# First raw-Bass version of the whole two-layer network: conformer convolution, stick-breaking attention, PEER expert routing and the layer norms, on five engines with hand-placed semaphores

A Trainium2 kernel in raw Bass, reviewed for correctness before it was run.

## The reference

~~~python
import math
import jax, jax.numpy as jnp
from jax import lax
import numpy as np
D_MODEL = 2048
BATCH = 1
SEQ = 256
DEPTH = 2
CHUNK = 64
N_A = DEPTH // 2
N_B = DEPTH - N_A
CONV_WIDTH = 31
SB_HEADS = 16
SB_HEAD_DIM = D_MODEL // SB_HEADS
Q_BLOCK = 128
PEER_HEADS = 8
N_KEYS = 128
N_EXPERTS = N_KEYS * N_KEYS
PEER_TOPK = 16
D_QUERY = 256
D_QHALF = D_QUERY // 2
TOKEN_BLOCK = 128
ALPHA = (2.0 * DEPTH) ** 0.25
DEEPNORM_BETA = (8.0 * DEPTH) ** -0.25
LN_EPS = 1e-5
kernel_name = "yoco_conformer_stickbreaking_peer"
def layer_norm(x, g, b):
    xf = x.astype(jnp.float32)
    mu = jnp.mean(xf, axis=-1, keepdims=True)
    var = jnp.mean(jnp.square(xf - mu), axis=-1, keepdims=True)
    y = (xf - mu) * lax.rsqrt(var + LN_EPS)
    return (y * g + b).astype(x.dtype)
def conformer_conv(x, w_in, b_in, w_dw, b_dw, ln_g, ln_b, w_out, b_out):
    h = x @ w_in + b_in
    a, gate = jnp.split(h, 2, axis=-1)
    h = a * jax.nn.sigmoid(gate)
    h = lax.conv_general_dilated(
        h, w_dw.astype(h.dtype), window_strides=(1,), padding=[(CONV_WIDTH - 1, 0)],
        dimension_numbers=("NWC", "WIO", "NWC"), feature_group_count=D_MODEL) + b_dw
    h = layer_norm(h, ln_g, ln_b)
    h = jax.nn.swish(h)
    return h @ w_out + b_out
def split_heads(t):
    b, s, _ = t.shape
    return t.reshape(b, s, SB_HEADS, SB_HEAD_DIM).transpose(0, 2, 1, 3)
def stick_breaking_attention(q, k, v):
    seq = q.shape[2]
    scale = SB_HEAD_DIM ** -0.5
    outs = []
    for blk in range(seq // Q_BLOCK):
        t0, t1 = blk * Q_BLOCK, (blk + 1) * Q_BLOCK
        qb = q[:, :, t0:t1]
        kb = k[:, :, :t1]
        vb = v[:, :, :t1]
        z = jnp.einsum("bhtd,bhsd->bhts", qb, kb,
                       preferred_element_type=jnp.float32) * scale
        t_idx = t0 + jnp.arange(Q_BLOCK)[:, None]
        s_idx = jnp.arange(t1)[None, :]
        mask = s_idx < t_idx
        log_one_minus = jnp.where(mask, jax.nn.log_sigmoid(-z), 0.0)
        log_rest = lax.cumsum(log_one_minus, axis=3, reverse=True) - log_one_minus
        att = jnp.where(mask, jnp.exp(jax.nn.log_sigmoid(z) + log_rest), 0.0)
        outs.append(jnp.einsum("bhts,bhsd->bhtd", att.astype(vb.dtype), vb))
    return jnp.concatenate(outs, axis=2)
def peer(x, w_q, sub_keys, u_tab, v_tab):
    b, s, d = x.shape
    n_tok = b * s
    xt = x.reshape(n_tok, d)
    q = (xt @ w_q).reshape(n_tok, PEER_HEADS, 2, D_QHALF)
    sc = jnp.einsum("thcd,hckd->thck", q, sub_keys,
                    preferred_element_type=jnp.float32)
    top_s, top_i = lax.top_k(sc, PEER_TOPK)
    cand_s = (top_s[:, :, 0, :, None] + top_s[:, :, 1, None, :]).reshape(
        n_tok, PEER_HEADS, PEER_TOPK * PEER_TOPK)
    cand_e = (top_i[:, :, 0, :, None] * N_KEYS + top_i[:, :, 1, None, :]).reshape(
        n_tok, PEER_HEADS, PEER_TOPK * PEER_TOPK)
    best_s, best_j = lax.top_k(cand_s, PEER_TOPK)
    experts = jnp.take_along_axis(cand_e, best_j, axis=-1)
    gates = jax.nn.softmax(best_s, axis=-1).astype(x.dtype)
    n_blk = n_tok // TOKEN_BLOCK
    def block_fn(args):
        xb, eb, gb = args
        u = u_tab[eb]
        h = jnp.einsum("thkd,td->thk", u, xb)
        coef = gb * jax.nn.gelu(h, approximate=False)
        return jnp.einsum("thk,thkd->td", coef, v_tab[eb])
    out = lax.map(block_fn, (xt.reshape(n_blk, TOKEN_BLOCK, d),
                             experts.reshape(n_blk, TOKEN_BLOCK, PEER_HEADS, PEER_TOPK),
                             gates.reshape(n_blk, TOKEN_BLOCK, PEER_HEADS, PEER_TOPK)))
    return out.reshape(b, s, d)
def setup_inputs(seed: int = 0) -> dict:
    key = jax.random.key(seed)
    ks = jax.random.split(key, 20)
    D = D_MODEL
    f32 = jnp.float32
    nrm = lambda k, shape, scale: jax.random.normal(k, shape, f32) * scale
    return {
        "x": jax.random.normal(ks[0], (BATCH, SEQ, D), f32),
        "conv_w_in": nrm(ks[1], (N_A, D, 2 * D), D ** -0.5),
        "conv_b_in": nrm(ks[2], (N_A, 2 * D), 0.02),
        "conv_w_dw": nrm(ks[3], (N_A, CONV_WIDTH, 1, D), CONV_WIDTH ** -0.5),
        "conv_b_dw": nrm(ks[4], (N_A, D), 0.02),
        "conv_ln_g": 1.0 + nrm(ks[5], (N_A, D), 0.02),
        "conv_ln_b": nrm(ks[6], (N_A, D), 0.02),
        "conv_w_out": nrm(ks[7], (N_A, D, D), D ** -0.5 * DEEPNORM_BETA),
        "conv_b_out": nrm(ks[8], (N_A, D), 0.02),
        "attn_w_kv": jnp.concatenate([
            nrm(ks[9], (D, D), D ** -0.5),
            nrm(ks[10], (D, D), D ** -0.5 * DEEPNORM_BETA)], axis=1),
        "attn_w_q": nrm(ks[11], (N_B, D, D), D ** -0.5),
        "attn_w_o": nrm(ks[12], (N_B, D, D), D ** -0.5 * DEEPNORM_BETA),
        "peer_w_q": nrm(ks[13], (DEPTH, D, PEER_HEADS * D_QUERY), D ** -0.5),
        "peer_sub_keys": nrm(ks[14], (DEPTH, PEER_HEADS, 2, N_KEYS, D_QHALF), D_QHALF ** -0.5),
        "peer_u": nrm(ks[15], (DEPTH, N_EXPERTS, D), D ** -0.5),
        "peer_v": nrm(ks[16], (DEPTH, N_EXPERTS, D), DEEPNORM_BETA),
        "ln_g": 1.0 + nrm(ks[17], (DEPTH, 2, D), 0.02),
        "ln_b": nrm(ks[18], (DEPTH, 2, D), 0.02),
    }
def reference(x, conv_w_in, conv_b_in, conv_w_dw, conv_b_dw, conv_ln_g, conv_ln_b,
              conv_w_out, conv_b_out, attn_w_kv, attn_w_q, attn_w_o,
              peer_w_q, peer_sub_keys, peer_u, peer_v, ln_g, ln_b):
    k_shared = None
    v_shared = None
    for i in range(DEPTH):
        if i < N_A:
            y = conformer_conv(x, conv_w_in[i], conv_b_in[i], conv_w_dw[i], conv_b_dw[i],
                               conv_ln_g[i], conv_ln_b[i], conv_w_out[i], conv_b_out[i])
        else:
            j = i - N_A
            q = split_heads(x @ attn_w_q[j])
            o = stick_breaking_attention(q, k_shared, v_shared)
            b, _, s, _ = o.shape
            y = o.transpose(0, 2, 1, 3).reshape(b, s, D_MODEL) @ attn_w_o[j]
        x = layer_norm(ALPHA * x + y, ln_g[i, 0], ln_b[i, 0])
        x = layer_norm(ALPHA * x + peer(x, peer_w_q[i], peer_sub_keys[i], peer_u[i], peer_v[i]),
                       ln_g[i, 1], ln_b[i, 1])
        if i == N_A - 1:
            kv = x @ attn_w_kv
            k_part, v_part = jnp.split(kv, 2, axis=-1)
            k_shared = split_heads(k_part)
            v_shared = split_heads(v_part)
    return x
_drawn_inputs = setup_inputs
def setup_inputs(seed=0):
    import zlib
    import numpy as np
    out = dict(_drawn_inputs(seed))
    spreads = {}
    factors = {}
    for name, (base, spread) in spreads.items():
        noise = np.random.default_rng([zlib.crc32(name.encode()), seed]).standard_normal(out[name].shape)
        drawn = base * np.exp(spread * noise) if base else spread * noise
        out[name] = __import__('jax').numpy.asarray(drawn.astype(out[name].dtype))
    for name, factor in factors.items():
        out[name] = (out[name] * factor).astype(out[name].dtype)
    return out
~~~

## The kernel

A first version; none has passed the check yet.

The kernel runs the whole two-layer model in one program in fp32. SP streams weight panels through a four-slot ring, PE projects into PSUM banks, and ACT and DVE evacuate and normalise. The same ring later holds expert rows that Pool gathers by index. One `work` tensor is shared by the phases through fixed-offset views, so that everything fits in SBUF. Residuals and the weighted sum of expert rows are accumulated in PSUM with scaled-identity and diagonal matmuls.

~~~python
from contextlib import ExitStack
import concourse.bass as bass
from concourse import mybir
F32 = mybir.dt.float32
U32 = mybir.dt.uint32
ALU = mybir.AluOpType
ACT = mybir.ActivationFunctionType
AX_X = mybir.AxisListType.X
P = 128
LN_EPS = 1e-5
TOPK = 16
RING = 4
LN_STEPS = 10
ROUTE_LOGITS = 122
ROUTE_INDEX = 135
ROUTE_STEPS = 138
def build(nc, x, conv_w_in, conv_b_in, conv_w_dw, conv_b_dw, conv_ln_g, conv_ln_b, conv_w_out, conv_b_out,
          attn_w_kv, attn_w_q, attn_w_o, peer_w_q, peer_sub_keys, peer_u, peer_v, ln_g, ln_b, out):
    _, S, D = x.shape
    KC = D // P
    TB = S // P
    W = conv_w_dw.shape[1]
    PAD = W - 1
    HEADS = D // P
    LAYERS, PH, _, NKEY, DQ = peer_sub_keys.shape
    HC = PH * 2
    NEXP = peer_u.shape[1]
    SLOTS = PH * TOPK
    GROUPS = SLOTS // RING
    ALPHA = (2.0 * LAYERS) ** 0.25
    SCALE = float(P) ** -0.5
    Q = D // 512
    PANELS = 8
    assert TB == 2 and KC == 16 and Q == 4 and NKEY == P and DQ == P and HC == KC
    P_OUT, P_WQ = 2 * PANELS, [3 * PANELS, 8 * PANELS]
    P_K, P_V, P_Q, P_O = 4 * PANELS, 5 * PANELS, 6 * PANELS, 7 * PANELS
    with ExitStack() as ctx:
        def sb(name, shape, dt=F32):
            return ctx.enter_context(nc.sbuf_tensor(name, shape, dt))
        def sem(name):
            return ctx.enter_context(nc.semaphore(name))
        ps = ctx.enter_context(nc.psum_tensor("ps", [P, 8, 512], F32))
        x_tok = sb("x_tok", [P, TB, D])
        x_chan = sb("x_chan", [P, KC, S])
        ring = sb("ring", [P, RING, 2 * D])
        ln_rows = sb("ln_rows", [P, 2, D])
        ident = sb("ident", [P, P])
        alpha_ident = sb("alpha_ident", [P, P])
        ones = sb("ones", [P, P])
        mean_ones = sb("mean_ones", [P, P])
        tri = sb("tri", [P, P])
        causal = sb("causal", [P, P])
        iota_i = sb("iota_i", [P, TOPK], mybir.dt.int32)
        iota_f = sb("iota_f", [P, TOPK])
        NB_IN = 2 * KC
        vec = sb("vec", [P, NB_IN + 3 * KC])
        taps = sb("taps", [P, W * KC])
        stats = sb("stats", [P, TB, Q, 6])
        mv = sb("mv", [P, TB, 2])
        lnv = sb("lnv", [P, TB, 4])
        index = sb("index", [P, TB, SLOTS], U32)
        gate = sb("gate", [P, TB, SLOTS])
        index_now = sb("index_now", [P, 2, RING], U32)
        h_now = sb("h_now", [P, RING])
        gelu_now = sb("gelu_now", [P, RING])
        coef_now = sb("coef_now", [P, RING])
        diag = sb("diag", [P, RING, P])
        key_s = sb("key_s", [P, HC, TOPK])
        key_i = sb("key_i", [P, HC, TOPK], U32)
        key_f = sb("key_f", [P, HC, TOPK])
        best_s = sb("best_s", [P, PH, TOPK])
        logits = sb("logits", [P, PH, TOPK])
        best_j = sb("best_j", [P, PH, TOPK], U32)
        row_j = sb("row_j", [P, 2, SLOTS], U32)
        row_f = sb("row_f", [P, 2, SLOTS])
        row_e = sb("row_e", [P, 2, SLOTS])
        gsum = sb("gsum", [P, 2, PH])
        work = sb("work", [P, 19500])
        def view(at, *shape):
            n = 1
            for d in shape:
                n *= d
            v = work[:, at:at + n]
            if len(shape) == 2:
                return v.rearrange("p (a b) -> p a b", a=shape[0])
            if len(shape) == 3:
                return v.rearrange("p (a b c) -> p a b c", a=shape[0], b=shape[1])
            return v
        conv = view(0, KC, S)
        squares = view(4096, KC, S)
        sig = view(8192, 2, S)
        hpad = view(8704, 2, PAD + S)
        acc_c = view(9300, 2, S)
        tap_c = view(9820, 2, W)
        ch_rstd = view(9900, 2, S)
        vec_raw = view(10500, P)
        taps_raw = view(10700, 4, P)
        bias_row = view(11300, D)
        q_chan = view(0, HC, S)
        score = view(4096, TB, HC * NKEY)
        pair_s = view(8192, PH, TOPK * TOPK)
        hot = view(10240, SLOTS, TOPK)
        sk_raw = view(13400, HC, P)
        sk_t = view(15448, HC, P)
        k_t = view(0, HEADS, S)
        v_tok = view(4096, TB, D)
        q_t = view(8192, HEADS, S)
        o_t = view(12288, HEADS, S)
        AW = S + P
        zc = view(16384, 2, AW)
        soft_a = view(16384 + 2 * AW, 2, AW)
        soft_b = view(16384 + 4 * AW, 2, AW)
        att = view(16384 + 6 * AW, 2, AW)
        consts = sem("consts")
        x_loaded, vec_loaded, bias_loaded = sem("x_loaded"), sem("vec_loaded"), sem("bias_loaded")
        rows_loaded, sk_loaded, stored = sem("rows_loaded"), sem("sk_loaded"), sem("stored")
        panel = [sem(f"panel{i}") for i in range(RING)]
        u_row = [sem(f"u_row{i}") for i in range(RING)]
        v_row = [sem(f"v_row{i}") for i in range(RING)]
        vec_t, vec_taken = sem("vec_t"), sem("vec_taken")
        xt_ready, xt_taken = sem("xt_ready"), sem("xt_taken")
        proj = sem("proj")
        chunk_taken = sem("chunk_taken")
        sig_ready = sem("sig_ready")
        glu_done = sem("glu_done")
        conv_steps = sem("conv_steps")
        ch_stat, ch_steps, ch_act = sem("ch_stat"), sem("ch_steps"), sem("ch_act")
        ln_steps = [sem(f"ln_steps{i}") for i in range(4)]
        ln_act = [sem(f"ln_act{i}") for i in range(4)]
        sk_ready, sk_taken = sem("sk_ready"), sem("sk_taken")
        score_ready, score_taken = sem("score_ready"), sem("score_taken")
        route = [sem(f"route{i}") for i in range(LAYERS)]
        route_exp = sem("route_exp")
        index_copied, pool_tick = sem("index_copied"), sem("pool_tick")
        u_used = sem("u_used")
        v_used = sem("v_used")
        gelu_done, coef_done, diag_done = sem("gelu_done"), sem("coef_done"), sem("diag_done")
        act_tick = sem("act_tick")
        v_taken = sem("v_taken")
        z_ready, rest_ready, o_ready = sem("z_ready"), sem("rest_ready"), sem("o_ready")
        z_abs, z_soft, z_logit, att_masked = sem("z_abs"), sem("z_soft"), sem("z_logit"), sem("att_masked")
        z_copied, z_log, att_exp, o_copied = sem("z_copied"), sem("z_log"), sem("att_exp"), sem("o_copied")
        u_tab = peer_u.rearrange("l e d -> (l e) d")
        v_tab = peer_v.rearrange("l e d -> (l e) d")
        def panel_chan(slot):
            return ring[:, slot, :].rearrange("p (c n) -> p c n", c=KC)
        def panel_tok(slot):
            return ring[:, slot, :].rearrange("p (c n) -> p c n", c=2)
        def row_tile(kind, i):
            return ring[:, 2 * kind + i // 2, (i % 2) * D:(i % 2 + 1) * D]
        def bank_cols(tb):
            return ps[:, Q * tb:Q * tb + Q, :].rearrange("p a b -> p (a b)")
        block = ctx.enter_context(nc.Block())
        @block.sync
        def _(sp):
            for tb in range(TB):
                sp.dma_start(x_tok[:, tb, :], x[0, tb * P:(tb + 1) * P, :]).then_inc(x_loaded, 16)
            def by_columns(w):
                return w.rearrange("(c p) n -> p c n", p=P)
            def load_chan(w, n, col, wait):
                if wait:
                    sp.wait_ge(proj, 2 * (n - RING + 1))
                sp.dma_start(panel_chan(n % RING), by_columns(w)[:, :, col:col + 256]).then_inc(panel[n % RING], 16)
            def load_tok(w, n, p):
                sp.wait_ge(proj, 2 * (n - RING + 1))
                sp.dma_start(panel_tok(n % RING), by_columns(w)[:, 2 * p:2 * p + 2, :]).then_inc(panel[n % RING], 16)
            def load_rows(n):
                if n:
                    sp.wait_ge(ln_steps[n - 1], TB * LN_STEPS)
                for i, w in enumerate((ln_g, ln_b)):
                    sp.dma_start(ln_rows[:, i, :], w[n // 2, n % 2:n % 2 + 1, :].partition_broadcast(P)) \
                      .then_inc(rows_loaded, 16)
            def load_keys(layer):
                sp.dma_start(sk_raw, peer_sub_keys[layer].rearrange("h c k d -> k (h c) d")).then_inc(sk_loaded, 16)
            w_in = conv_w_in[0]
            for n in range(RING):
                load_chan(w_in, n, (n % 2) * D + (n // 2) * 256, False)
                if n == 0:
                    sp.dma_start(vec_raw[0:NB_IN, :], conv_b_in.rearrange("l (r p) -> (l r) p", p=P)).then_inc(vec_loaded, 16)
                    for i, w in enumerate((conv_b_dw, conv_ln_g, conv_ln_b)):
                        at = NB_IN + i * KC
                        sp.dma_start(vec_raw[at:at + KC, :], w.rearrange("l (r p) -> (l r) p", p=P)).then_inc(vec_loaded, 16)
                    taps_by_row = conv_w_dw.rearrange("l w o (c p) -> (l w o c) p", p=P)
                    RT = W * KC // 4
                    sp.dma_start(taps_raw[0:RT, :, :], taps_by_row.rearrange("(r q) p -> q r p", q=RT)).then_inc(vec_loaded, 16)
            load_rows(0)
            sp.dma_start(bias_row[0:1, :], conv_b_out).then_inc(bias_loaded, 16)
            load_keys(0)
            with sp.Fori(1, 2 * PANELS // RING) as i:
                for s in range(RING):
                    sp.wait_ge(proj, 2 * RING * i + (2 * s - 2 * RING + 2))
                    sp.dma_start(panel_chan(s), by_columns(w_in)[:, :, bass.ds(i * 512 + ((s % 2) * D + (s // 2) * 256), 256)]) \
                      .then_inc(panel[s], 16)
            for p in range(PANELS):
                load_tok(conv_w_out[0], P_OUT + p, p)
            for p in range(PANELS):
                load_chan(peer_w_q[0], P_WQ[0] + p, p * 256, True)
            load_rows(1)
            for p in range(PANELS):
                if p == 0:
                    sp.wait_ge(u_used, RING + TB * SLOTS)
                if p == 2:
                    sp.wait_ge(v_used, RING + TB * SLOTS)
                load_chan(attn_w_kv, P_K + p, p * 256, True)
            load_rows(2)
            for p in range(PANELS):
                sp.wait_ge(proj, 2 * (P_V + p - RING + 1))
                sp.dma_start(panel_tok(p % RING), by_columns(attn_w_kv)[:, 2 * p:2 * p + 2, D:2 * D]).then_inc(panel[p % RING], 16)
            for p in range(PANELS):
                load_chan(attn_w_q[0], P_Q + p, p * 256, True)
            for p in range(PANELS):
                load_tok(attn_w_o[0], P_O + p, p)
                if p == RING - 1:
                    sp.wait_ge(o_copied, HEADS)
                    load_keys(1)
            for p in range(PANELS):
                load_chan(peer_w_q[1], P_WQ[1] + p, p * 256, True)
            load_rows(3)
            for tb in range(TB):
                sp.wait_ge(ln_steps[3], LN_STEPS * (tb + 1))
                sp.dma_start(out[0, tb * P:(tb + 1) * P, :], x_tok[:, tb, :]).then_inc(stored, 16)
            sp.wait_ge(stored, 16 * TB)
        @block.gpsimd
        def _(pool):
            pool.memset(ones[:, :], 1.0).then_inc(consts, 1)
            pool.memset(mean_ones[:, :], 1.0 / D).then_inc(consts, 1)
            pool.iota(iota_i[:, :], pattern=[[1, TOPK]], base=0, channel_multiplier=0).then_inc(consts, 1)
            pool.wait_ge(consts, 3)
            pool.affine_select(ident[:, :], ones[:, :], pattern=[[-1, P]], base=0, channel_multiplier=1,
                               compare_op=ALU.is_equal, fill=0.0).then_inc(consts, 1)
            pool.affine_select(tri[:, :], ones[:, :], pattern=[[-1, P]], base=0, channel_multiplier=1,
                               compare_op=ALU.is_ge, fill=0.0).then_inc(consts, 1)
            pool.affine_select(causal[:, :], ones[:, :], pattern=[[1, P]], base=0, channel_multiplier=-1,
                               compare_op=ALU.is_gt, fill=0.0).then_inc(consts, 1)
            pool.tensor_copy(iota_f[:, :], iota_i[:, :]).then_inc(consts, 1)
            pool.wait_ge(consts, 7)
            pool.tensor_scalar(alpha_ident[:, :], ident[:, :], ALPHA, None, ALU.mult).then_inc(consts, 1)
            for layer in range(LAYERS):
                for tb in range(TB):
                    pool.wait_ge(route[layer], ROUTE_STEPS * tb + ROUTE_INDEX)
                    if tb == 0:
                        pool.wait_ge(proj, 2 * (P_WQ[layer] + PANELS))
                    base = (layer * TB + tb) * GROUPS
                    with pool.Fori(0, GROUPS // 2) as i:
                        for half in range(2):
                            pool.tensor_copy(index_now[:, half, :],
                                             index[:, tb, bass.ds(i * (2 * RING) + half * RING, RING)]).then_inc(index_copied, 1)
                            pool.wait_ge(index_copied, i * 2 + (base + half + 1))
                            pool.sem_inc(pool_tick, 1)
                            pool.wait_ge(u_used, i * (2 * RING) + ((base + half) * RING + RING))
                            pool.sem_inc(pool_tick, 1)
                            for s in range(RING):
                                pool.indirect_dma_start(
                                    row_tile(0, s), None, u_tab,
                                    bass.IndirectOffsetOnAxis(ap=index_now[:, half, s:s + 1], axis=0)).then_inc(u_row[s], 16)
                            pool.wait_ge(v_used, i * (2 * RING) + ((base + half) * RING + RING))
                            pool.sem_inc(pool_tick, 1)
                            for s in range(RING):
                                pool.indirect_dma_start(
                                    row_tile(1, s), None, v_tab,
                                    bass.IndirectOffsetOnAxis(ap=index_now[:, half, s:s + 1], axis=0)).then_inc(v_row[s], 16)
        @block.tensor
        def _(pe):
            pe.sem_inc(v_used, RING)
            def turn_x(n):
                for tb in range(TB):
                    if n == 0:
                        pe.wait_ge(x_loaded, 16 * TB)
                        pe.wait_ge(vec_taken, 2)
                    else:
                        pe.wait_ge(ln_steps[n - 1], LN_STEPS * (tb + 1))
                    for j in range(KC // 4):
                        for c in range(4):
                            mm = pe.transpose(ps[:, Q * tb + j, c * P:(c + 1) * P],
                                              x_tok[:, tb, (4 * j + c) * P:(4 * j + c + 1) * P], ident[:, :])
                        mm.then_inc(xt_ready, 1)
            def project_chan(n0, taken0):
                with pe.Fori(0, PANELS // RING) as i:
                    for s in range(RING):
                        pe.wait_ge(panel[s], i * 16 + 16 * (n0 // RING + 1))
                        for m in range(2):
                            j = 2 * s + m
                            pe.wait_ge(chunk_taken, i * 8 + (taken0 + j + 1))
                            for k in range(KC):
                                mm = pe.matmul(ps[:, j, 0:S], panel_chan(s)[:, k, m * P:(m + 1) * P], x_chan[:, k, :],
                                               start=(k == 0), stop=(k == KC - 1))
                            mm.then_inc(proj, 1)
            def project_tok(n0, operand, first, ready):
                for p in range(PANELS):
                    n = n0 + p
                    pe.wait_ge(panel[n % RING], 16 * (n // RING + 1))
                    for kk in range(2):
                        k = 2 * p + kk
                        ready(k)
                        for tb in range(TB):
                            for q in range(Q):
                                mm = pe.matmul(ps[:, Q * tb + q, :], operand[:, k, tb * P:(tb + 1) * P],
                                               panel_tok(n % RING)[:, kk, q * 512:(q + 1) * 512],
                                               start=(first and k == 0), stop=(k == KC - 1), skip_group_check=True)
                    mm.then_inc(proj, 2)
            def residual(tb, q):
                return pe.matmul(ps[:, Q * tb + q, :], alpha_ident[:, :], x_tok[:, tb, q * 512:(q + 1) * 512],
                                 start=True, stop=True, skip_group_check=True)
            pe.wait_ge(consts, 8)
            pe.wait_ge(vec_loaded, 16 * 5)
            nv = NB_IN + 3 * KC
            pe.transpose(ps[:, 0, 0:nv], vec_raw[0:nv, :], ident[0:nv, 0:nv]).then_inc(vec_t, 1)
            RT = W * KC // 4
            for r in range(4):
                mm = pe.transpose(ps[:, 1, r * RT:(r + 1) * RT], taps_raw[0:RT, r, :], ident[0:RT, 0:RT])
            mm.then_inc(vec_t, 1)
            turn_x(0)
            pe.wait_ge(xt_taken, KC // 4 * TB)
            with pe.Fori(0, 2 * PANELS // RING) as i:
                for pair in range(2):
                    for kind in range(2):
                        s = 2 * pair + kind
                        pe.wait_ge(panel[s], i * 16 + 16)
                        for m in range(2):
                            bank = 2 * pair + m
                            if kind == 0:
                                pe.wait_ge(glu_done, i * 4 + (bank + 1))
                            for k in range(KC):
                                mm = pe.matmul(ps[:, bank, kind * S:(kind + 1) * S], panel_chan(s)[:, k, m * P:(m + 1) * P],
                                               x_chan[:, k, :], start=(k == 0), stop=(k == KC - 1))
                            mm.then_inc(proj, 1)
            def residual_bias(tb, q):
                residual(tb, q)
                pe.matmul(ps[:, Q * tb + q, :], ones[0:1, :], bias_row[0:1, q * 512:(q + 1) * 512],
                          start=False, stop=True, skip_group_check=True)
            pe.wait_ge(glu_done, 4 + KC)
            pe.wait_ge(bias_loaded, 16)
            for b in range(7):
                residual_bias(b // Q, b % Q)
            for k in range(KC):
                pe.wait_ge(conv_steps, (W + 1) * (k + 2))
                mm = pe.matmul(ps[:, 7, 0:S], mean_ones[:, :], conv[:, k, :], start=(k == 0), stop=(k == KC - 1))
            mm.then_inc(ch_stat, 1)
            for k in range(KC):
                pe.wait_ge(ch_act, k // 4 + 1)
                mm = pe.matmul(ps[:, 7, S:2 * S], mean_ones[:, :], squares[:, k, :], start=(k == 0), stop=(k == KC - 1))
            mm.then_inc(ch_stat, 1)
            pe.wait_ge(ch_steps, 5)
            residual_bias(1, 3)
            project_tok(P_OUT, conv, False, lambda k: pe.wait_ge(ch_act, 6 + k))
            def peer(layer):
                turn_x(1 + 2 * layer)
                pe.wait_ge(sk_loaded, 16 * (layer + 1))
                for j in range(HC // 4):
                    pe.wait_ge(xt_taken, 8 * (1 + 2 * layer) + j + 1)
                    for c in range(4):
                        mm = pe.transpose(ps[:, j, c * P:(c + 1) * P], sk_raw[:, 4 * j + c, :], ident[:, :])
                    mm.then_inc(sk_ready, 1)
                pe.wait_ge(xt_taken, 8 * (2 + 2 * layer))
                pe.wait_ge(sk_taken, 4 * (layer + 1))
                project_chan(P_WQ[layer], 48 * layer)
                for tb in range(TB):
                    for hc in range(HC):
                        j = Q * tb + hc // 4
                        pe.wait_ge(chunk_taken, 8 + 48 * layer + (hc + 1 if hc >= 8 else KC))
                        mm = pe.matmul(ps[:, j, (hc % 4) * P:(hc % 4 + 1) * P], q_chan[:, hc, tb * P:(tb + 1) * P],
                                       sk_t[:, hc, :], start=True, stop=True)
                        if hc % 4 == 3:
                            mm.then_inc(score_ready, 1)
                for tb in range(TB):
                    pe.wait_ge(score_taken, 8 * layer + 4 * (tb + 1))
                    for q in range(Q):
                        residual(tb, q)
                    base = (layer * TB + tb) * GROUPS
                    with pe.Fori(0, GROUPS) as i:
                        for s in range(RING):
                            pe.wait_ge(diag_done, i * RING + (base * RING + s + 1))
                            pe.wait_ge(v_row[s], i * 16 + (base + 1) * 16)
                            for q in range(Q):
                                mm = pe.matmul(ps[:, Q * tb + q, :], diag[:, s, :], row_tile(1, s)[:, q * 512:(q + 1) * 512],
                                               start=False, stop=True, skip_group_check=True)
                            mm.then_inc(v_used, 1)
            peer(0)
            turn_x(2)
            pe.wait_ge(xt_taken, 24)
            project_chan(P_K, 16)
            pe.wait_ge(chunk_taken, 8 + 32)
            project_tok(P_V, x_chan, True, lambda k: None)
            pe.wait_ge(v_taken, 8)
            project_chan(P_Q, 32)
            pe.wait_ge(chunk_taken, 8 + 48)
            for it in range(HEADS + 2):
                if it < HEADS:
                    h = it
                    if h >= 2:
                        pe.wait_ge(z_copied, h - 1)
                        pe.wait_ge(z_soft, 2 * (h - 1))
                    pe.matmul(ps[:, h % 2, 0:S], k_t[:, h, 0:P], q_t[:, h, :], start=True, stop=True)
                    pe.matmul(ps[:, h % 2, S:AW], k_t[:, h, P:S], q_t[:, h, P:S], start=True, stop=True).then_inc(z_ready, 1)
                if 1 <= it <= HEADS:
                    h = it - 1
                    b = 2 + h % 2
                    pe.wait_ge(z_soft, 2 * (h + 1))
                    if h >= 2:
                        pe.wait_ge(z_logit, h - 1)
                    pe.matmul(ps[:, b, 0:S], tri[:, :], soft_b[:, h % 2, 0:S], start=True, stop=False, skip_group_check=True)
                    pe.matmul(ps[:, b, P:S], ones[:, :], soft_b[:, h % 2, S:AW], start=False, stop=True, skip_group_check=True)
                    pe.matmul(ps[:, b, S:AW], tri[:, :], soft_b[:, h % 2, S:AW], start=True, stop=True,
                              skip_group_check=True).then_inc(rest_ready, 1)
                if it >= 2:
                    h = it - 2
                    b = 4 + h % 2
                    pe.wait_ge(att_masked, h + 1)
                    if h >= 2:
                        pe.wait_ge(o_copied, h - 1)
                    pe.matmul(ps[:, b, 0:S], v_tok[:, 0, h * P:(h + 1) * P], att[:, h % 2, 0:S],
                              start=True, stop=False, skip_group_check=True)
                    pe.matmul(ps[:, b, P:S], v_tok[:, 1, h * P:(h + 1) * P], att[:, h % 2, S:AW],
                              start=False, stop=True, skip_group_check=True).then_inc(o_ready, 1)
            pe.wait_ge(o_copied, HEADS)
            for b in range(8):
                residual(b // Q, b % Q)
            project_tok(P_O, o_t, False, lambda k: None)
            peer(1)
        @block.scalar
        def _(act):
            act.sem_inc(chunk_taken, 8)
            def take_x(n):
                for b in range(8):
                    tb, j = b // Q, b % Q
                    act.wait_ge(xt_ready, 8 * n + b + 1)
                    act.activation(x_chan[:, 4 * j:4 * j + 4, tb * P:(tb + 1) * P],
                                   ps[:, b, :].rearrange("p (a b) -> p a b", a=4), ACT.Copy).then_inc(xt_taken, 1)
            def take_chunks(to, n0, scale):
                for j in range(KC):
                    act.wait_ge(proj, 2 * n0 + j + 1)
                    act.activation(to[:, j, :], ps[:, j % 8, 0:S], ACT.Copy, scale=scale).then_inc(chunk_taken, 1)
            def norm(n, tb):
                v = lnv[:, tb, :]
                act.wait_ge(ln_steps[n], LN_STEPS * tb + 6)
                act.activation(v[:, 1:2], v[:, 0:1], ACT.Sqrt).then_inc(ln_act[n], 1)
                act.wait_ge(ln_steps[n], LN_STEPS * tb + 8)
                act.activation(x_tok[:, tb, :], bank_cols(tb), ACT.Identity, scale=v[:, 2:3], bias=v[:, 3:4]).then_inc(ln_act[n], 1)
            act.wait_ge(vec_t, 1)
            act.activation(vec[:, :], ps[:, 0, 0:NB_IN + 3 * KC], ACT.Copy).then_inc(vec_taken, 1)
            act.wait_ge(vec_t, 2)
            act.activation(taps[:, :], ps[:, 1, 0:W * KC], ACT.Copy).then_inc(vec_taken, 1)
            take_x(0)
            act.wait_ge(vec_taken, 2)
            with act.Fori(0, KC // 4) as i:
                for b in range(4):
                    act.wait_ge(proj, i * 8 + (4 * (b // 2) + b % 2 + 3))
                    act.sem_inc(act_tick, 1)
                    act.wait_ge(glu_done, i * 4 + (b + 3))
                    act.sem_inc(act_tick, 1)
                    act.activation(sig[:, b % 2, :], ps[:, b, S:2 * S], ACT.Sigmoid,
                                   bias=vec[:, bass.ds(i * 4 + (KC + b), 1)]).then_inc(sig_ready, 1)
            for q in range(4):
                act.wait_ge(ch_steps, q + 1)
                act.activation(squares[:, 4 * q:4 * q + 4, :], conv[:, 4 * q:4 * q + 4, :], ACT.Square).then_inc(ch_act, 1)
            act.wait_ge(ch_steps, 5)
            act.activation(ch_rstd[:, 1, :], ch_rstd[:, 0, :], ACT.Sqrt).then_inc(ch_act, 1)
            for k in range(KC):
                act.wait_ge(ch_steps, 7 + k // 4)
                act.activation(conv[:, k, :], conv[:, k, :], ACT.Silu, scale=vec[:, NB_IN + KC + k:NB_IN + KC + k + 1],
                               bias=vec[:, NB_IN + 2 * KC + k:NB_IN + 2 * KC + k + 1]).then_inc(ch_act, 1)
            def peer(layer):
                for tb in range(TB):
                    norm(2 * layer, tb)
                take_x(1 + 2 * layer)
                for j in range(4):
                    act.wait_ge(sk_ready, 4 * layer + j + 1)
                    act.activation(sk_t[:, 4 * j:4 * j + 4, :], ps[:, j, :].rearrange("p (a b) -> p a b", a=4),
                                   ACT.Copy).then_inc(sk_taken, 1)
                take_chunks(q_chan, P_WQ[layer], 1.0)
                for b in range(8):
                    act.wait_ge(score_ready, 8 * layer + b + 1)
                    act.activation(score[:, b // Q, (b % Q) * 512:(b % Q + 1) * 512], ps[:, b, :], ACT.Copy).then_inc(score_taken, 1)
                for tb in range(TB):
                    act.wait_ge(route[layer], ROUTE_STEPS * tb + ROUTE_LOGITS)
                    act.activation(logits[:, :, :], logits[:, :, :], ACT.Exp).then_inc(route_exp, 1)
                for tb in range(TB):
                    base = (layer * TB + tb) * GROUPS
                    with act.Fori(0, GROUPS) as i:
                        act.wait_ge(u_used, i * RING + (base * RING + 2 * RING))
                        act.activation(gelu_now[:, :], h_now[:, :], ACT.Gelu).then_inc(gelu_done, 1)
                        act.wait_ge(coef_done, i + (base + 1))
                        for s in range(RING):
                            act.wait_ge(v_used, i * RING + (base * RING + s + 1))
                            act.activation(diag[:, s, :], ident[:, :], ACT.Copy, scale=coef_now[:, s:s + 1]).then_inc(diag_done, 1)
                    norm(2 * layer + 1, tb)
            peer(0)
            take_x(2)
            take_chunks(k_t, P_K, 1.0)
            act.wait_ge(proj, 2 * (P_V + PANELS))
            for b in range(8):
                act.activation(v_tok[:, b // Q, (b % Q) * 512:(b % Q + 1) * 512], ps[:, b, :], ACT.Copy).then_inc(v_taken, 1)
            take_chunks(q_t, P_Q, SCALE)
            act.preload_act_table_set("natural_log_exp_and_others")
            for it in range(HEADS + 2):
                if it < HEADS:
                    h = it
                    act.wait_ge(z_ready, h + 1)
                    if h >= 2:
                        act.wait_ge(z_logit, h - 1)
                    act.activation(zc[:, h % 2, :], ps[:, h % 2, 0:AW], ACT.Copy).then_inc(z_copied, 1)
                    act.wait_ge(z_abs, h + 1)
                    act.activation(soft_a[:, h % 2, :], soft_a[:, h % 2, :], ACT.Exp, scale=-1.0).then_inc(z_log, 1)
                    act.wait_ge(z_log, 2 * h + 1)
                    act.activation(soft_a[:, h % 2, :], soft_a[:, h % 2, :], ACT.Ln, bias=1.0).then_inc(z_log, 1)
                if 1 <= it <= HEADS:
                    h = it - 1
                    act.wait_ge(z_logit, h + 1)
                    if h >= 2:
                        act.wait_ge(o_ready, h - 1)
                    act.activation(att[:, h % 2, :], soft_a[:, h % 2, :], ACT.Exp).then_inc(att_exp, 1)
                if it >= 2:
                    h = it - 2
                    act.wait_ge(o_ready, h + 1)
                    act.activation(o_t[:, h, :], ps[:, 4 + h % 2, 0:S], ACT.Copy).then_inc(o_copied, 1)
            peer(1)
        @block.vector
        def _(dve):
            dve.sem_inc(u_used, RING)
            dve.sem_inc(glu_done, 4)
            dve.memset(hpad[:, :, 0:PAD], 0.0).then_inc(conv_steps, W + 1)
            dve.wait_ge(vec_taken, 2)
            taps_by = taps[:, :].rearrange("p (w c) -> p w c", c=KC)
            STEPS = W + 1
            with dve.Fori(0, KC // 4) as i:
                for b in range(4):
                    e = b % 2
                    at = (b + 1) * STEPS
                    dve.wait_ge(sig_ready, i * 4 + (b + 1))
                    dve.scalar_tensor_tensor(out=hpad[:, e, PAD:], in0=ps[:, b, 0:S], scalar=vec[:, bass.ds(i * 4 + b, 1)],
                                             in1=sig[:, e, :], op0=ALU.add, op1=ALU.mult).then_inc(glu_done, 1)
                    dve.tensor_copy(tap_c[:, e, :], taps_by[:, :, bass.ds(i * 4 + b, 1)].rearrange("p w c -> p (w c)")) \
                       .then_inc(conv_steps, 1)
                    dve.wait_ge(conv_steps, i * (4 * STEPS) + (at + 1))
                    dve.wait_ge(glu_done, i * 4 + (4 + b + 1))
                    dve.tensor_scalar(acc_c[:, e, :], hpad[:, e, 0:S], tap_c[:, e, 0:1],
                                      vec[:, bass.ds(i * 4 + (NB_IN + b), 1)], ALU.mult, ALU.add).then_inc(conv_steps, 1)
                    for w in range(1, W):
                        dve.wait_ge(conv_steps, i * (4 * STEPS) + (at + 1 + w))
                        to = acc_c[:, e, :] if w < W - 1 else conv[:, bass.ds(i * 4 + b, 1), :].rearrange("p a b -> p (a b)")
                        dve.scalar_tensor_tensor(out=to, in0=hpad[:, e, w:w + S], scalar=tap_c[:, e, w:w + 1],
                                                 in1=acc_c[:, e, :], op0=ALU.mult, op1=ALU.add).then_inc(conv_steps, 1)
            dve.wait_ge(ch_stat, 1)
            for q in range(4):
                c = conv[:, 4 * q:4 * q + 4, :]
                dve.tensor_tensor(out=c, in0=c, in1=ps[:, 7:8, 0:S].to_broadcast([P, 4, S]), op=ALU.subtract).then_inc(ch_steps, 1)
            dve.wait_ge(ch_stat, 2)
            dve.tensor_scalar(ch_rstd[:, 0, :], ps[:, 7, S:2 * S], LN_EPS, None, ALU.add).then_inc(ch_steps, 1)
            dve.wait_ge(ch_act, 5)
            dve.reciprocal(ch_rstd[:, 0, :], ch_rstd[:, 1, :]).then_inc(ch_steps, 1)
            dve.wait_ge(ch_steps, 6)
            for q in range(4):
                c = conv[:, 4 * q:4 * q + 4, :]
                dve.tensor_tensor(out=c, in0=c, in1=ch_rstd[:, 0:1, :].to_broadcast([P, 4, S]), op=ALU.mult).then_inc(ch_steps, 1)
            def norm(n, blocks):
                for tb in blocks:
                    at = LN_STEPS * tb
                    for q in range(Q):
                        dve.bn_stats(stats[:, tb, q, :], ps[:, Q * tb + q, :]).then_inc(ln_steps[n], 1)
                    dve.wait_ge(ln_steps[n], at + 4)
                    dve.bn_aggr(mv[:, tb, :], stats[:, tb, :, :]).then_inc(ln_steps[n], 1)
                    dve.wait_ge(ln_steps[n], at + 5)
                    dve.tensor_scalar(lnv[:, tb, 0:1], mv[:, tb, 1:2], LN_EPS, None, ALU.add).then_inc(ln_steps[n], 1)
                    dve.wait_ge(ln_act[n], 2 * tb + 1)
                    dve.reciprocal(lnv[:, tb, 2:3], lnv[:, tb, 1:2]).then_inc(ln_steps[n], 1)
                    dve.wait_ge(ln_steps[n], at + 7)
                    dve.scalar_tensor_tensor(out=lnv[:, tb, 3:4], in0=mv[:, tb, 0:1], scalar=-1.0, in1=lnv[:, tb, 2:3],
                                             op0=ALU.mult, op1=ALU.mult).then_inc(ln_steps[n], 1)
                    dve.wait_ge(ln_act[n], 2 * tb + 2)
                    dve.wait_ge(rows_loaded, 32 * (n + 1))
                    dve.tensor_tensor(out=x_tok[:, tb, :], in0=x_tok[:, tb, :], in1=ln_rows[:, 0, :], op=ALU.mult).then_inc(ln_steps[n], 1)
                    dve.wait_ge(ln_steps[n], at + 9)
                    dve.tensor_tensor(out=x_tok[:, tb, :], in0=x_tok[:, tb, :], in1=ln_rows[:, 1, :], op=ALU.add).then_inc(ln_steps[n], 1)
            def top16(values, indices, table, rows, at, done):
                for r in range(rows):
                    dve.max(values(r)[:, 0:8], table(r)).then_inc(done, 1)
                dve.wait_ge(done, at + rows)
                for r in range(rows):
                    dve.max_index(indices(r)[:, 0:8], values(r)[:, 0:8], table(r)).then_inc(done, 1)
                dve.wait_ge(done, at + 2 * rows)
                for r in range(rows):
                    dve.match_replace(table(r), values(r)[:, 0:8], table(r), -3.0e38).then_inc(done, 1)
                dve.wait_ge(done, at + 3 * rows)
                for r in range(rows):
                    dve.max(values(r)[:, 8:16], table(r)).then_inc(done, 1)
                dve.wait_ge(done, at + 4 * rows)
                for r in range(rows):
                    dve.max_index(indices(r)[:, 8:16], values(r)[:, 8:16], table(r)).then_inc(done, 1)
                dve.wait_ge(done, at + 5 * rows)
            def routing(layer, tb):
                done = route[layer]
                at = ROUTE_STEPS * tb
                dve.wait_ge(score_taken, 8 * layer + 4 * (tb + 1))
                top16(lambda r: key_s[:, r, :], lambda r: key_i[:, r, :],
                      lambda r: score[:, tb, r * NKEY:(r + 1) * NKEY], HC, at, done)
                halves = key_s[:, :, :].rearrange("p (h c) k -> p h c k", c=2)
                dve.tensor_tensor(out=pair_s[:, :, :].rearrange("p h (a b) -> p h a b", a=TOPK),
                                  in0=halves[:, :, 0, :].unsqueeze(3).to_broadcast([P, PH, TOPK, TOPK]),
                                  in1=halves[:, :, 1, :].unsqueeze(2).to_broadcast([P, PH, TOPK, TOPK]),
                                  op=ALU.add).then_inc(done, 1)
                dve.wait_ge(done, at + 81)
                top16(lambda r: best_s[:, r, :], lambda r: best_j[:, r, :], lambda r: pair_s[:, r, :], PH, at + 81, done)
                dve.tensor_tensor(out=logits[:, :, :], in0=best_s[:, :, :],
                                  in1=best_s[:, :, 0:1].to_broadcast([P, PH, TOPK]), op=ALU.subtract).then_inc(done, 1)
                flat_j = best_j[:, :, :].rearrange("p h k -> p (h k)")
                dve.tensor_scalar(row_j[:, 0, :], flat_j, 4, None, ALU.logical_shift_right).then_inc(done, 1)
                dve.tensor_scalar(row_j[:, 1, :], flat_j, TOPK - 1, None, ALU.bitwise_and).then_inc(done, 1)
                dve.wait_ge(done, at + 124)
                dve.tensor_copy(row_f[:, 0, :], row_j[:, 0, :]).then_inc(done, 1)
                dve.tensor_copy(row_f[:, 1, :], row_j[:, 1, :]).then_inc(done, 1)
                dve.tensor_copy(key_f[:, :, :], key_i[:, :, :]).then_inc(done, 1)
                dve.wait_ge(done, at + 127)
                keys = key_f[:, :, :].rearrange("p (h c) k -> p h c k", c=2)
                hot_hk = hot[:, :, :].rearrange("p (h k) a -> p h k a", h=PH)
                for c in range(2):
                    dve.tensor_tensor(out=hot[:, :, :], in0=row_f[:, c, :].unsqueeze(2).to_broadcast([P, SLOTS, TOPK]),
                                      in1=iota_f[:, :].unsqueeze(1).to_broadcast([P, SLOTS, TOPK]), op=ALU.is_equal).then_inc(done, 1)
                    dve.wait_ge(done, at + 128 + 3 * c)
                    dve.tensor_tensor(out=hot_hk, in0=hot_hk, in1=keys[:, :, c, :].unsqueeze(2).to_broadcast([P, PH, TOPK, TOPK]),
                                      op=ALU.mult).then_inc(done, 1)
                    dve.wait_ge(done, at + 129 + 3 * c)
                    dve.tensor_reduce(row_e[:, c, :], hot[:, :, :], AX_X, ALU.add).then_inc(done, 1)
                    dve.wait_ge(done, at + 130 + 3 * c)
                dve.scalar_tensor_tensor(out=row_e[:, 0, :], in0=row_e[:, 0, :], scalar=float(NKEY), in1=row_e[:, 1, :],
                                         op0=ALU.mult, op1=ALU.add).then_inc(done, 1)
                dve.wait_ge(done, at + 134)
                dve.tensor_scalar(index[:, tb, :], row_e[:, 0, :], float(layer * NEXP), None, ALU.add).then_inc(done, 1)
                dve.wait_ge(route_exp, TB * layer + tb + 1)
                dve.tensor_reduce(gsum[:, 0, :], logits[:, :, :], AX_X, ALU.add).then_inc(done, 1)
                dve.wait_ge(done, at + 136)
                dve.reciprocal(gsum[:, 1, :], gsum[:, 0, :]).then_inc(done, 1)
                dve.wait_ge(done, at + 137)
                dve.tensor_tensor(out=gate[:, tb, :].rearrange("p (h k) -> p h k", k=TOPK), in0=logits[:, :, :],
                                  in1=gsum[:, 1, :].unsqueeze(2).to_broadcast([P, PH, TOPK]), op=ALU.mult).then_inc(done, 1)
                dve.wait_ge(done, at + 138)
            def peer(layer):
                dve.wait_ge(proj, 2 * (P_WQ[layer]))
                norm(2 * layer, range(TB))
                for tb in range(TB):
                    routing(layer, tb)
                for tb in range(TB):
                    base = (layer * TB + tb) * GROUPS
                    with dve.Fori(0, GROUPS) as i:
                        for s in range(RING):
                            dve.wait_ge(u_row[s], i * 16 + (base + 1) * 16)
                            dve.scalar_tensor_tensor(out=row_tile(0, s), in0=row_tile(0, s), scalar=1.0, in1=x_tok[:, tb, :],
                                                     op0=ALU.mult, op1=ALU.mult, accum_out=h_now[:, s:s + 1]).then_inc(u_used, 1)
                        if layer or tb:
                            dve.wait_ge(diag_done, i * RING + base * RING)
                        dve.wait_ge(gelu_done, i + (base + 1))
                        dve.tensor_tensor(out=coef_now[:, :], in0=gelu_now[:, :], in1=gate[:, tb, bass.ds(i * RING, RING)],
                                          op=ALU.mult).then_inc(coef_done, 1)
                    dve.wait_ge(v_used, RING + (base + GROUPS) * RING)
                    norm(2 * layer + 1, [tb])
            peer(0)
            for it in range(HEADS + 1):
                if it < HEADS:
                    h = it
                    e = h % 2
                    z = ps[:, e, 0:AW]
                    dve.wait_ge(z_copied, h + 1)
                    if h >= 2:
                        dve.wait_ge(att_exp, h - 1)
                    dve.scalar_tensor_tensor(out=soft_a[:, e, :], in0=z, scalar=-1.0, in1=zc[:, e, :],
                                             op0=ALU.mult, op1=ALU.max).then_inc(z_abs, 1)
                    dve.wait_ge(z_log, 2 * h + 2)
                    if h >= 2:
                        dve.wait_ge(rest_ready, h - 1)
                    dve.scalar_tensor_tensor(out=soft_b[:, e, :], in0=z, scalar=0.0, in1=soft_a[:, e, :],
                                             op0=ALU.max, op1=ALU.add).then_inc(z_soft, 1)
                    dve.wait_ge(z_soft, 2 * h + 1)
                    diagonal = soft_b[:, e, :].rearrange("p (a b) -> p a b", b=P)[:, 0:3:2, :]
                    dve.tensor_tensor(out=diagonal, in0=diagonal, in1=causal[:, :].unsqueeze(1).to_broadcast([P, 2, P]),
                                      op=ALU.mult).then_inc(z_soft, 1)
                if it >= 1:
                    h = it - 1
                    e = h % 2
                    dve.wait_ge(rest_ready, h + 1)
                    dve.wait_ge(z_copied, h + 1)
                    dve.tensor_tensor(out=soft_a[:, e, :], in0=zc[:, e, :], in1=ps[:, 2 + e, 0:AW], op=ALU.subtract).then_inc(z_logit, 1)
                    dve.wait_ge(att_exp, h + 1)
                    diagonal = att[:, e, :].rearrange("p (a b) -> p a b", b=P)[:, 0:3:2, :]
                    dve.scalar_tensor_tensor(out=diagonal, in0=diagonal, scalar=1.0,
                                             in1=causal[:, :].unsqueeze(1).to_broadcast([P, 2, P]),
                                             op0=ALU.min, op1=ALU.mult).then_inc(att_masked, 1)
            peer(1)
_INS = ["x", "conv_w_in", "conv_b_in", "conv_w_dw", "conv_b_dw", "conv_ln_g", "conv_ln_b", "conv_w_out", "conv_b_out",
        "attn_w_kv", "attn_w_q", "attn_w_o", "peer_w_q", "peer_sub_keys", "peer_u", "peer_v", "ln_g", "ln_b"]
def kernel(**inputs):
    import numpy as np
    import concourse.bacc as bacc
    from concourse.bass_utils import run_bass_kernel_spmd
    nc = bacc.Bacc("TRN2", target_bir_lowering=False, num_devices=1)
    arrays, args = {}, []
    for name in _INS:
        a = np.ascontiguousarray(inputs[name])
        arrays[f"in_{name}"] = a
        args.append(nc.dram_tensor(f"in_{name}", a.shape, mybir.dt.from_np(a.dtype), kind="ExternalInput").ap())
    out = nc.dram_tensor("out_dram", inputs["x"].shape, F32, kind="ExternalOutput").ap()
    build(nc, *args, out)
    r = run_bass_kernel_spmd(nc, [arrays], core_ids=[0])
    return r.results[0]["out_dram"]
~~~

## The check

The check is the build for the chip, then a run in the instruction-level simulator with its race detector on. The run must end, and the outputs must be finite and agree with the reference within bounds. The ways it can end:

A. it passes
B. a data race: two accesses to the same memory (SBUF, PSUM or DRAM) that nothing orders, a PSUM bank conflict among them
C. a semaphore race: a wait that different increments can meet, or an increment or clear that is not ordered with a wait and can change what the wait sees
D. deadlock or hang: instructions wait on each other for ever, whether the build finds the cycle, the simulator stops, or the run times out
E. NaN or inf turns up in an output or on the way
F. wrong values: finite, but they differ from the reference by more than the check allows
G. a read of memory that was never written or still holds another tile's data, or an access out of bounds
H. the build refuses the kernel: no space, an operand or instruction that the hardware rules do not allow, or a check of the builder such as low-precision accumulation
I. the chip stops the program with an error

## The review, before the run

**Space.** The named tensors come to about 210,350 bytes per partition against about 208 KiB usable. The highest view, `att`, ends at 19456 of 19500. The fit is tight but holds.

**Weight ring.** Panel n waits for `proj` at 2*(n-3), so its slot has been consumed, and each `panel[s]` has one DMA in flight. The `Fori` form 8i+2s-6 gives the same numbers. `P_K` waits for `u_used` and `v_used` at 4+256 before it takes the slots back from the gathered rows. Safe.

**GLU and depthwise convolution.** `conv_steps` rises by 32 for the memset and 32 per chunk, which matches PE's `(W + 1) * (k + 2)`. `sig` and the banks are released through `glu_done` with the right offset of 4. Safe.

**Channel norm, bank 7.** PE puts the mean into `ps[:, 7, 0:S]`. DVE reads it in four subtractions, each raising `ch_steps`. ACT squares quarter q after `ch_steps` q+1.

PE then starts `ps[:, 7, S:2 * S]` after only `pe.wait_ge(ch_act, k // 4 + 1)`. For k=0 that proves only subtraction 0 is finished. Subtractions 1 to 3 still read columns 0:S of the same bank on all partitions, at over 1 µs each, while PE writes the other half. Nothing orders them.

The Trainium skill's PSUM page says disjoint columns of one bank and quadrant still collide. This is a bank conflict. The later `pe.wait_ge(ch_steps, 5)` protects only the residual.

**Layer norms.** There are ten `ln_steps` per block, with ACT entering at 6 and 8 and `ln_act` at 2 per block. `rows_loaded` reaches 32*(n+1) and the rows are reloaded only after the previous norm. Safe.

**Routing.** The steps are 80+1+40+1+2+3+6+1+1+3 = 138, with logits at 122 and index at 135. Same-engine reads after writes are waited for. Safe.

**Expert loop.** For global group g, Pool waits for `u_used` and `v_used` at 4g+4, and `index_now` alternates halves. `diag` waits for `v_used` at 4g+s+1, and `gelu_done` and `coef_done` are at g+1.

The `diag_done` guard on `coef_now` is skipped for layer 0, block 0. There the protection is only that ACT finishes its diagonals before the next Gelu increments `gelu_done`. This is probably enough.

**Attention.** The softplus form, the `tri` suffix sum and the causal masks agree with the reference. Banks 0/1, 2/3 and 4/5 alternate under `z_soft`, `z_logit` and `o_copied`. The software pipeline over `it` has no cycle of waits. Safe.

**Overlays in `work`.** Most are separated by whole phases. The exception is the second key load:

- `sk_raw = view(13400, HC, P)` covers 13400 to 15448.
- `o_t = view(12288, HEADS, S)` covers 12288 to 16384, so heads 4 to 12 overlap it.
- SP issues `load_keys(1)` at `p == RING - 1`, after `sp.wait_ge(o_copied, HEADS)` and `proj` at 2*P_O.

Those waits show that `o_t` has been written and that the query panels are consumed. They do not show that `project_tok(P_O, o_t, ...)` has read it.

PE has eight residual matmuls and panels 0 and 1 to do before it reaches head 4, so the 1 MiB key DMA runs concurrently with those reads. The load would be safe behind a wait for `proj` to pass the output panels that read the overlapped heads. As written it is an unordered DMA write against PE reads, and it would also corrupt the attention output.

**Semaphores.** Each counter is raised by one engine or by DMAs awaited in full. The initial credits on `u_used`, `v_used`, `glu_done` and `chunk_taken` come from the engine that later raises them. No shared-increment hazard was found.

**Numerics and uninitialised memory.** Masked logits stay small, and `min` with 1.0 precedes the mask. Every transposed row of `vec_raw` and `taps_raw` is loaded. The one build risk is the size-1 `rearrange` of the tap slice, along with argument forms that cannot be confirmed by reading.

The places that deserve least trust are bank 7 in the channel norm, which comes first in time, and `load_keys(1)` over `o_t`. Either one alone is a race.

Chances: A 4%, B 78%, C 3%, D 3%, E 1%, F 3%, G 1%, H 6%, I 1%.
Forecast: B

## The result

The version failed with a data race.

~~~text
PsumBankConflict: PSUM bank conflict (core 0): PE WRITE(ps) and the earlier DVE READ(ps) both use PSUM bank 7, partitions 0-31, and nothing orders them: the earlier instruction is DVE instruction #533 and engine PE is only synchronized with DVE instructions through #530. Two engines may not access one 2048-byte PSUM bank within the same 32-partition quadrant at the same time, reads included and whether or not their bytes overlap (here partitions 0-127 on DVE and 0-127 on PE): the bank is one single-ported RAM per partition and the hardware does not arbitrate. On trn2 the NEFF runs to completion and NRT reports TRAINIUM_NC_ERROR_TYPE_PSUM_COLLISION (NRT_EXEC_COMPLETED_WITH_ERR, code 1004), a colliding read can return corrupted data and a colliding Activation or DVE write is mostly dropped; measured for every pairing of a PE write, an Activation read or write and a DVE read or write in one block, clean across quadrants and across banks. Order the two with a semaphore wait, or put them on different banks. (neuron-cc's scheduler fences such pairs, in a pass concourse does not run; Tile serializes the accesses to each PSUM bank.)
Prior Instruction I-4042 : DVE TensorTensor out=[dt.float32@work_set+3072:[[19500, 128], [1, 1024]]] in=[dt.float32@work_set+3072:[[19500, 128], [1, 1024]], dt.float32@ps_set+3584:[[4096, 128], [0, 4], [1, 256]]] op=AluOpType.subtract  update:S[ch_steps]++1
Current Instruction I-871 :  PE Matmult wait:S[ch_act]>=1 out=[dt.float32@ps_set+3840:[[4096, 128], [1, 256]]] in=[dt.float32@work_set+4096:[[19500, 128], [1, 256]], dt.float32@mean_ones_set:[[128, 128], [1, 128]]] start_tensor_calc=True stop_tensor_calc=False tile_size=(128, 128) tile_position=(0, 0) 
~~~

## The repair

A later version passed the same check. Against the failing version:

~~~diff
--- before.py
+++ after.py
@@ -100,8 +100,8 @@
         score = view(4096, TB, HC * NKEY)
         pair_s = view(8192, PH, TOPK * TOPK)
         hot = view(10240, SLOTS, TOPK)
-        sk_raw = view(13400, HC, P)
-        sk_t = view(15448, HC, P)
+        sk_raw = view(16384, HC, P)
+        sk_t = view(13400, HC, P)
         k_t = view(0, HEADS, S)
         v_tok = view(4096, TB, D)
         q_t = view(8192, HEADS, S)
@@ -330,7 +330,7 @@
                           start=False, stop=True, skip_group_check=True)
             pe.wait_ge(glu_done, 4 + KC)
             pe.wait_ge(bias_loaded, 16)
-            for b in range(7):
+            for b in range(6):
                 residual_bias(b // Q, b % Q)
             for k in range(KC):
                 pe.wait_ge(conv_steps, (W + 1) * (k + 2))
@@ -338,9 +338,10 @@
             mm.then_inc(ch_stat, 1)
             for k in range(KC):
                 pe.wait_ge(ch_act, k // 4 + 1)
-                mm = pe.matmul(ps[:, 7, S:2 * S], mean_ones[:, :], squares[:, k, :], start=(k == 0), stop=(k == KC - 1))
+                mm = pe.matmul(ps[:, 6, 0:S], mean_ones[:, :], squares[:, k, :], start=(k == 0), stop=(k == KC - 1))
             mm.then_inc(ch_stat, 1)
             pe.wait_ge(ch_steps, 5)
+            residual_bias(1, 2)
             residual_bias(1, 3)
             project_tok(P_OUT, conv, False, lambda k: pe.wait_ge(ch_act, 6 + k))
             def peer(layer):
@@ -545,7 +546,7 @@
                 c = conv[:, 4 * q:4 * q + 4, :]
                 dve.tensor_tensor(out=c, in0=c, in1=ps[:, 7:8, 0:S].to_broadcast([P, 4, S]), op=ALU.subtract).then_inc(ch_steps, 1)
             dve.wait_ge(ch_stat, 2)
-            dve.tensor_scalar(ch_rstd[:, 0, :], ps[:, 7, S:2 * S], LN_EPS, None, ALU.add).then_inc(ch_steps, 1)
+            dve.tensor_scalar(ch_rstd[:, 0, :], ps[:, 6, 0:S], LN_EPS, None, ALU.add).then_inc(ch_steps, 1)
             dve.wait_ge(ch_act, 5)
             dve.reciprocal(ch_rstd[:, 0, :], ch_rstd[:, 1, :]).then_inc(ch_steps, 1)
             dve.wait_ge(ch_steps, 6)
~~~

## Which parts matter

Each of these was run through the same check:

- only the part of the repair at lines 103 to 104 (from `sk_raw = view(13400, HC, P)`) of the failing version: failed with a data race, as before
- only the part of the repair at lines 333 to 333 (from `for b in range(7):`) of the failing version: failed with a data race, as before
- only the part of the repair at lines 548 to 548 (from `dve.tensor_scalar(ch_rstd[:, 0, :], ps[:, 7, S:2 * S], LN_EPS, None, A`) of the failing version: failed with a data race, as before
- the repair without its part at lines 103 to 104 (from `sk_raw = view(13400, HC, P)`) of the failing version: failed with a data race ("RaceCondition: Single-core race (core 0) / READ(work) without proper synchronization with prior op WRITE(work) that updates sk_loaded to 32, but this READ only waited on sk_loaded >= 16. / Prior Instruction I-203 :  SP DMACopy wait:S[o_copied]>=16 out=[dt.float32@work_set+13400:[[19500, 128], [128, 16], [1, 128]]] in=[dt.float32@in_peer_sub_keys_set+262144:[[512, 32], [16384, 16], [1, 512]]] queue=qSPDynamicHW mode=Copy oob_is_err=True cce_op=AluOpType.bypass single_packet=False dst_dge_shape=(262144, 4, 512, 16, 1048576, 32, 0, 1) ant_dge_precooked=Fals")
- the repair without its part at lines 333 to 333 (from `for b in range(7):`) of the failing version: passed the check
- the repair without its part at lines 341 to 344 (from `mm = pe.matmul(ps[:, 7, S:2 * S], mean_ones[:, :], squares[:, k, :], s`) of the failing version: failed with a data race, as before

## Why

**The fault.** The channel norm kept two statistics in the two halves of one PSUM bank. PE wrote the mean to `ps[:, 7, 0:S]`. DVE then subtracted it in four quarters, each reading `ps[:, 7:8, 0:S]` and raising `ch_steps` by one. PE wrote the variance to the other half, `ps[:, 7, S:2 * S]`, behind `pe.wait_ge(ch_act, k // 4 + 1)`.

For k=0 that wait is `ch_act` >= 1. ACT raises `ch_act` to 1 after its first Square, which waited for `ch_steps` >= 1. The chain therefore proves only that subtraction q=0 is done. Nothing orders subtractions q=1 to q=3 before the first variance matmul.

**How the message follows.** The prior instruction writes `work_set+3072`. Quarter q starts at 4 * q * 256, so 3072 is q=3, DVE #533. The four subtractions follow one another in program order, so #530, the last one PE is synchronised with, is q=0. The current matmul reads `work_set+4096`, the start of `squares`, with `start_tensor_calc=True`, so it is k=0. The bytes are disjoint, but the bank and all partitions are shared. `pe.wait_ge(ch_steps, 5)` comes after the sixteen variance matmuls and guards only what PE does after it, the residual first.

**What removes it.** The part at 341 to 344 moves the variance to `ps[:, 6, 0:S]`. The repair without it fails as before. It cures the conflict rather than hiding it: bank 6's earlier readers were closed by `xt_taken`, DVE reads it only after `ch_stat` 2, and PE reuses it only after `ch_steps` 5. That part also adds `residual_bias(1, 2)` after the same wait, because the bank now starts that late.

Line 548 makes DVE read the new place. Alone it fails as before. The repair without it was not run; by the code DVE would then read columns of bank 7 that hold no variance.

Line 333 is not needed to pass: the repair without it passed. With `range(7)`, bank 6 gets an early residual and bias, the variance overwrites the first half of their columns with `start`, and the later `residual_bias(1, 2)` starts again. The change only drops wasted matmuls.

**A second, separate race.** Lines 103 to 104 have nothing to do with bank 7, yet the repair without them fails. There `load_keys(1)` writes 13400 to 15448 of `work`, over heads 4 to 12 of `o_t`, which spans 12288 to 16384. Its wait on `o_copied` shows that ACT has written `o_t`, not that PE has read it. The message's `sk_loaded >= 16` is PE's wait in `peer(0)`, since only PE waits on that semaphore.

The repair puts `sk_raw` at 16384 to 18432, over `zc`, `soft_a` and part of `soft_b`, which are finished with once `o_copied` reaches 16. `sk_t` moves to 13400 because its old range would overlap the new `sk_raw`. PE's layer-1 key transposes, which gate ACT's write of `sk_t`, follow the `o_t` matmuls in program order.

**Not settled.** The reading instruction of the second race is not printed; that it is a matmul of `project_tok(P_O, o_t, ...)` follows from the code. Keeping bank 7 and waiting for `ch_steps` 4 before the variance matmuls, together with lines 103 to 104, should also pass; not run.

## On a chip

Yes: the Trainium skill's PSUM page says a TensorE write and a VectorE read of one bank and quadrant are not arbitrated even at disjoint columns, that the run ends with status 1004, and that colliding reads mostly return wrong data. By the skill's timing figures, one 1024-element Square takes about 1 µs, while the three remaining subtractions need more than 3 µs, so an overlap is likely, but no chip run is shown. The key load over `o_t` would let PE multiply key bytes in place of attention outputs if the DMA landed first; that rests on the code.

## The review in hindsight

The review forecast B and named this conflict as the first in time. The deciding step was following the wait back to what it proves: "For k=0 that proves only subtraction 0 is finished. Subtractions 1 to 3 still read columns 0:S of the same bank on all partitions". It then judged by bank rather than by column, and saw that `pe.wait_ge(ch_steps, 5)` stands too late to help.

It also named the second race, `load_keys(1)` over `o_t`, and the run without lines 103 to 104 bears it out. There too it asked which access the wait stands for: `o_copied` reports the write of `o_t`, and the hazard was its read. It proposed a later wait on `proj` where the repair moved the buffer; the wait was not run. No real flaw shows in the steps that decided the forecast.

## What to carry to other kernels

When two results share a PSUM bank, order every engine's accesses by bank and quadrant, not by column. When a reader works in several pieces, check that the wait covers the last piece and not just the first.

When a buffer is laid over another, a wait or an explicit drain before the new write must prove that every read of the old buffer is done; a semaphore its writer raises on writing does not prove that those bytes have been read. After a race is repaired, run the check again: here the first report named one race, and the run without lines 103 to 104 showed another.
